# A change to a kernel

A Trainium2 kernel in raw Bass. Each change is traced through the code before it is run; then its result is given, and at the end why.

## The inputs

From the reference program:

~~~python
D_MODEL = 1024
BATCH = 1
SEQ = 256
DEPTH = 2
N_MIXERS = 2
N_CONV_LAYERS = (DEPTH + 1) // 2
N_POOL_LAYERS = DEPTH // 2
CONV_WIDTH = 3
POOL_WINDOWS = (2, 4, 8, 16)
N_POOL_GROUPS = len(POOL_WINDOWS)
POOL_GROUP_W = D_MODEL // N_POOL_GROUPS
N_KEYS = 128
N_EXPERTS = N_KEYS * N_KEYS
PEER_HEADS = 8
PEER_TOPK = 16
D_QUERY = 256
D_HALF = D_QUERY // 2
TOK_CHUNK = 128
N_MOD = 6
EPS = 1e-6
kernel_name = "hybrid_shortconv_pool_peer_adaln"
_drawn_inputs = setup_inputs
def setup_inputs(seed: int = 0) -> dict:
    key = jax.random.key(seed)
    ks = jax.random.split(key, 20)
    D = D_MODEL
    nrm = lambda k, shape, s: jax.random.normal(k, shape, jnp.float32) * s
    inv = D ** -0.5
    return {
        "x": nrm(ks[0], (BATCH, SEQ, D), 1.0),
        "c": nrm(ks[1], (BATCH, D), 1.0),
        "norm1_g": 1.0 + nrm(ks[2], (DEPTH, D), 0.05),
        "norm2_g": 1.0 + nrm(ks[3], (DEPTH, D), 0.05),
        "w_mod": nrm(ks[4], (DEPTH, D, N_MOD * D), 0.5 * inv),
        "b_mod": nrm(ks[5], (DEPTH, N_MOD * D), 0.02),
        "conv_w_in": nrm(ks[6], (N_CONV_LAYERS, D, 3 * D), inv),
        "conv_w": nrm(ks[7], (N_CONV_LAYERS, CONV_WIDTH, D), CONV_WIDTH ** -0.5),
        "conv_w_out": nrm(ks[8], (N_CONV_LAYERS, D, D), inv),
        "pool_w_in": nrm(ks[9], (N_POOL_LAYERS, D, D), inv),
        "pool_w_grp": nrm(ks[10], (N_POOL_LAYERS, N_POOL_GROUPS, POOL_GROUP_W, POOL_GROUP_W), POOL_GROUP_W ** -0.5),
        "pool_scale": 1.0 + nrm(ks[11], (N_POOL_LAYERS, D), 0.1),
        "pool_w_out": nrm(ks[12], (N_POOL_LAYERS, D, D), inv),
        "peer_w_q": nrm(ks[13], (DEPTH, D, PEER_HEADS * D_QUERY), inv),
        "peer_k1": nrm(ks[14], (DEPTH, N_KEYS, D_HALF), D_HALF ** -0.5),
        "peer_k2": nrm(ks[15], (DEPTH, N_KEYS, D_HALF), D_HALF ** -0.5),
        "peer_u": nrm(ks[16], (DEPTH, N_EXPERTS, D), inv),
        "peer_v": nrm(ks[17], (DEPTH, N_EXPERTS, D), 0.5),
        "final_g": 1.0 + nrm(ks[18], (D,), 0.05),
    }
def setup_inputs(seed=0):
    import zlib
    import numpy as np
    out = dict(_drawn_inputs(seed))
    spreads = {}
    factors = {}
    for name, (base, spread) in spreads.items():
        noise = np.random.default_rng([zlib.crc32(name.encode()), seed]).standard_normal(out[name].shape)
        drawn = base * np.exp(spread * noise) if base else spread * noise
        out[name] = __import__('jax').numpy.asarray(drawn.astype(out[name].dtype))
    for name, factor in factors.items():
        out[name] = (out[name] * factor).astype(out[name].dtype)
    return out
~~~

## The kernel

This version passes the check below. Parts that the changes do not touch are left out, as marked.

~~~python
from contextlib import ExitStack
import concourse.bass as bass
from concourse import mybir
F32 = mybir.dt.float32
F32R = mybir.dt.float32r
BF16 = mybir.dt.bfloat16
U32 = mybir.dt.uint32
ALU = mybir.AluOpType
ACT = mybir.ActivationFunctionType
AX_X = mybir.AxisListType.X
P = 128
D = 1024
DC = D // P
T = 256
TC = T // P
LAYERS = 2
NEXT = 5
MODS = 6
HEADS = 8
KEYS = 128
TOPK = 16
HALF = KEYS // 2
EPS = 1e-6
RING = 4
AHEAD = 3
# ... lines 26 to 28 left out
SET = 8
SETS = P // SET
PAIRS = SET // 2
TURN = 76
FIRST_SET = 80
BANKS = 4
FOLDS = BANKS + KEYS - FIRST_SET
PARTS = 3
CHUNK = 1024
CHUNKS = KEYS * P // CHUNK
WRING = 4
WTILES = 2
# ... lines 41 to 51 left out
HEAD = [(1, 0, 1), (1, 1, 1), (1, 2, 2), (1, 4, 2), (1, 6, 2), (0, 0, 2), (0, 2, 2), (0, 4, 2), (0, 6, 1), (0, 7, 1)]
# ... lines 53 to 56 left out
    for layer, runs in enumerate(STREAM):
# ... lines 58 to 61 left out
class Steps:
    def __init__(self, eng, sem):
        self.eng, self.sem, self.n = eng, sem, 0
# ... lines 65 to 70 left out
    def link(self, ins):
        self.need(self.did(ins))
def program(nc, small, x_in, k_t, w_mod, conv_in, conv_out, query, up, down, pool_in, pool_group, pool_out,
            x_spill, out):
    AT, TILES = places()
    tiles_of = {("conv_in", 0): conv_in, ("conv_out", 0): conv_out, ("pool_in", 1): pool_in,
                ("pool_group", 1): pool_group, ("pool_out", 1): pool_out}
    for layer in range(LAYERS):
        for name, src in (("query", query), ("up", up), ("down", down)):
            tiles_of[name, layer] = src[layer]
    with ExitStack() as ctx:
        def sb(name, shape, dt):
            return ctx.enter_context(nc.sbuf_tensor(name, shape, dt))
        def sem(name):
            return ctx.enter_context(nc.semaphore(name))
        A = sb("acts", [P, KEYS * T], F32)
        raw = sb("raw", [P, RING, D], F32)
        high = [sb(f"high{s}", [P, DC, P], F32R) for s in range(RING)]
        low = [sb(f"low{s}", [P, DC, P], F32R) for s in range(RING)]
        mov = sb("mov", [P, DC, 2, T], F32R)
        mov_h, mov_l = mov[:, :, 0], mov[:, :, 1]
# ... lines 92 to 94 left out
        cact = sb("cact", [P, DC], F32)
        ctmp = sb("ctmp", [P, DC], F32)
        ones = sb("ones", [P, P], F32)
        eps = sb("eps", [P, 1], F32)
        warm = sb("warm", [P, 1], F32)
        zeros = sb("zeros", [P, P], BF16)
        added = sb("added", [P, T], F32)
        GT0, DEST = added[:, 0:P], added[:, P:T].bitcast(U32)
        tok = sb("tok", [P, 1], F32)
# ... lines 104 to 119 left out
        macc = part(4096, MODS * D).rearrange("p (m n) -> p m n", m=MODS)
        keys = part(15360, 2 * P).rearrange("p (s n) -> p s n", s=2)
        B0 = HALF * T
        mhead = part(B0, 2 * DC * D).rearrange("p (m k n) -> p m k n", m=2, k=DC)
# ... lines 124 to 145 left out
        SC = part(o, T)
# ... lines 147 to 163 left out
        ps = psum("ps", 2)
        gp = psum("gp", 2)
        acc = psum("acc", 4)
        raw_full = [sem(f"raw_full{s}") for s in range(RING)]
        high_ready = sem("high_ready")
        low_ready = sem("low_ready")
        product = sem("product")
# ... lines 171 to 176 stand in the diff
        mtile_in = [sem(f"mtile_in{n}") for n in range(2)]
        shift2_in = [sem(f"shift2_in{n}") for n in range(2)]
        shift2_used = sem("shift2_used")
        mtile_used = sem("mtile_used")
        next_in = [sem(f"next_in{n}") for n in range(NEXT)]
        next_used = sem("next_used")
# ... lines 183 to 188 stand in the diff
        cexp = sem("cexp")
        x_ready = sem("x_ready")
        warmed = sem("warmed")
        sq_done, stat_done, sd_done = sem("sq_done"), sem("stat_done"), sem("sd_done")
# ... lines 193 to 195 left out
        soft_in, soft_exp = sem("soft_in"), sem("soft_exp")
        picked, landed, weighed = sem("picked"), sem("landed"), sem("weighed")
# ... lines 198 to 201 left out
        scattered, weighted = sem("scattered"), sem("weighted")
        wh_ready, wl_ready = sem("wh_ready"), sem("wl_ready")
# ... lines 204 to 212 left out
        def tile_row(s):
            return raw[:, s]
        def flat(t):
            return t[:].rearrange("p a b -> p (a b)")
        def side(m):
            return acc[:, m % 4] if m % 4 < 2 else ps[:, m % 4 - 2]
# ... lines 219 to 224 stand in the diff
            sp.sem_inc(mtile_used, 2)
            sp.sem_inc(next_used, NEXT)
            sp.dma_start(sm[:], small).then_inc(small_in, 16)
            def load(layer, name, j, s):
                n0 = AT[layer, name]
                static = isinstance(j, int)
                if not static or n0 + j >= RING:
                    sp.wait_ge(low_ready, j + (n0 - RING + 1))
                src = tiles_of[name, layer]
                src = src[j] if static else src[bass.ds(j, 1)].rearrange("a p n -> (a p) n")
                sp.dma_start(tile_row(s), src).then_inc(raw_full[s], 16)
            def load_mod(layer, m, k, t, slot):
                sp.wait_ge(mtile_used, t + 1)
                sp.dma_start(mtile[:, slot], w_mod[layer, k * P:(k + 1) * P, m * D:(m + 1) * D]
                             ).then_inc(mtile_in[slot], 16)
            for n, (m, k, ks) in enumerate(HEAD):
                if n == 2:
                    sp.dma_start(A[:, 0:DC * T], x_in).then_inc(x_in_s, 16)
                if n == len(HEAD) - 2:
                    load(0, "conv_in", 0, 0)
                sp.dma_start(mhead[:, m, k:k + ks],
                             w_mod[0, k * P:(k + ks) * P, m * D:(m + 1) * D].rearrange("(k p) n -> p k n", p=P)
                             ).then_inc(mhead_in[n], 16)
# ... lines 248 to 250 left out
            for t in range(1, 32):
# ... lines 252 to 255 left out
                for u in range(2 * DC):
                    if behind[u] == t:
                        load_mod(0, *mods[u], u, u % 2)
# ... lines 259 to 264 stand in the diff
                                 ).then_inc(shift2_in[n % 2], 16)
            def run(layer, name, tiles, first=0):
                with sp.Fori(0, tiles // RING) as i:
                    for s in range(RING):
                        load(layer, name, i * RING + (first + s), s)
            def clear(layer, at):
                cols = bass.ds(at, CHUNK) if not isinstance(at, int) else slice(at, at + CHUNK)
                sp.dma_start(rows[layer][:, cols], nothing).then_inc(zeroed[layer], 16)
            sp.wait_ge(const_ready, 5)
            for layer in range(LAYERS):
# ... lines 275 to 278 left out
                for j in range(16):
                    load(layer, "query", j, j % RING)
                    if j % 2:
                        k = j // 2
                        if layer == 0:
                            sp.wait_ge(shift2_used, k + 1)
                        else:
                            sp.wait_ge(z_ready, DC)
# ... lines 287 to 310 left out
                else:
                    sp.dma_start(keys, k_t[1]).then_inc(keys_in, 16)
                    def next_mod(i, q):
                        sp.wait_ge(next_used, i * NEXT + (q + 1))
# ... lines 315 to 317 left out
                    for q in range(8):
                        if q >= RING:
                            load(0, "down", HALF + q, q % RING)
                        if q < NEXT:
                            sp.wait_ge(next_used, q + 1)
                            sp.dma_start(ntile[:, q], w_mod[1, 0:P, q * D:(q + 1) * D]).then_inc(next_in[q], 16)
# ... lines 324 to 328 left out
            for n in range(4):
                sp.wait_ge(xr_done, 4 * DC + 2 * n + 2)
                sp.dma_start(out[:, 2 * n * T:(2 * n + 2) * T],
                             A[:, B0 + 2 * n * T:B0 + (2 * n + 2) * T]).then_inc(stored, 16)
            sp.wait_ge(stored, 4 * 16)
        @block.gpsimd
        def _(pool):
            nc.gpsimd.memset(ones[:], 1.0).then_inc(const_ready, 1)
            nc.gpsimd.memset(eps[:], EPS).then_inc(const_ready, 1)
            nc.gpsimd.memset(zeros[:], 0.0).then_inc(const_ready, 1)
            nc.gpsimd.memset(macc[:, 2:MODS].rearrange("p m n -> p (m n)"), 0.0).then_inc(const_ready, 1)
            nc.gpsimd.memset(nothing, 0.0).then_inc(const_ready, 1)
            def add_gates(layer, p):
                pool.wait_ge(picked, layer * HEADS + p + 1)
                if layer or p:
                    pool.wait_ge(landed, 16 * TOPK * (layer * HEADS + p))
                for k in range(TOPK):
                    col = p * TOPK + k
# ... lines 347 to 353 stand in the diff
                n = WTILES * P
                at = i * (WRING * n) + s * n
                cols = bass.ds(at, n) if not isinstance(at, int) else slice(at, at + n)
                nc.gpsimd.dma_start(wt[s], rows[layer][:, cols]).then_inc(wt_in[s], 16)
            for layer in range(LAYERS):
                pool.wait_ge(zeroed[layer], 16 * CHUNKS)
                for p in range(HEADS):
                    add_gates(layer, p)
                pool.wait_ge(landed, 16 * TOPK * HEADS * (layer + 1))
                for s in range(WRING):
                    if s == 1:
                        pool.wait_ge(product, AT[layer, "down"] + RING)
# ... lines 366 to 370 left out
        def _(act):
            act.sem_inc(evac_act, 2)
            act.sem_inc(evac_dve, 2)
            def round_tile(n, s):
                act.wait_ge(product, n + 1)
                nc.scalar.activation(flat(high[s]), tile_row(s), ACT.Copy).then_inc(high_ready, 1)
            def arrived(k, s):
                act.wait_ge(raw_full[s], k * 16)
            def ahead(i, n0, s):
# ... lines 380 to 390 stand in the diff
            def load_table(func):
                warm_count[0] += 1
                nc.scalar.activation(warm[:], eps[:], func).then_inc(warmed, 1)
                act.wait_ge(warmed, warm_count[0])
            warm_count = [0]
            def square(c):
                nc.scalar.activation(sq[:, c], X[:, c], ACT.Square).then_inc(sq_done, 1)
            def norm(k):
# ... lines 399 to 409 left out
                if k == 0:
                    for n in range(AHEAD):
                        arrived(1, n)
                        nc.scalar.activation(flat(high[n]), tile_row(n), ACT.Copy).then_inc(high_ready, 1)
                shift = mod[:, (3 * (k % 2)) * DC:(3 * (k % 2) + 1) * DC]
                act.wait_ge(mod_taken, (2, 5, 7, 8)[k])
# ... lines 416 to 442 left out
            for layer in range(LAYERS):
# ... lines 444 to 463 left out
                for s in range(RING):
                    ahead(0, n0, s)
                    if s < 2:
                        act.wait_ge(product, n0 + s + 1 + RING)
                        nc.scalar.activation(A[:, B1 + s * T:B1 + (s + 1) * T], ps[:, s, 0:T], ACT.Copy
                                             ).then_inc(evac_act, 1)
# ... lines 470 to 476 left out
                act.wait_ge(evac_act, 2 + layer * (16 + KEYS) + 16)
                act.wait_ge(spilled, 16 * (layer + 1))
                n0 = AT[layer, "up"]
                def gelu(i, first, s):
                    ahead(i, n0 + first, s)
                    act.wait_ge(product, i * RING + (n0 + first + s + 1 + RING))
                    nc.scalar.activation(A[:, bass.ds(i * (RING * T) + (first + s) * T, T)],
                                         ps[:, s % 2, 0:T], ACT.Gelu).then_inc(evac_act, 1)
                def gelus(first, trips):
                    with act.Fori(0, trips) as i:
                        for s in range(RING):
                            gelu(i, first, s)
                for n in range(8):
                    gelu(0, n - n % RING, n % RING)
                    act.wait_ge(score_done, 8 * layer + n + 1)
                    if n == 0:
# ... lines 493 to 512 stand in the diff
                    return A[:, bass.ds(i * (RING * T) + (FIRST_SET + s) * T, T)]
                def gelu_sum(i, s):
                    act.wait_ge(folded, i * RING + (k0 + s + 1))
                    nc.scalar.activation(place(i, s), place(i, s), ACT.Gelu).then_inc(evac_act, 1)
# ... lines 517 to 542 stand in the diff
                            ahead(i, n0 + first, s)
                            weight(i * RING + (first + s + AHEAD), (s + AHEAD) % RING, i * (RING // WTILES) + (first + s + AHEAD) // WTILES)
                    last = n0 + first + HALF - RING
                    if half == 1:
                        load_table(ACT.Sqrt)
                    ahead(0, last, 0)
                    weight(first + HALF - 1, RING - 1, (first + HALF - 1) // WTILES)
                    if half == 0:
# ... lines 551 to 571 left out
        def _(dve):
            steps = Steps(dve, step)
            did, need, link = steps.did, steps.need, steps.link
            def turn(v, n):
                return v.rearrange("p (r n) -> p r n", n=n)
            def rest_of(n):
                if n < TILES:
                    dve.wait_ge(high_ready, n + 1)
                    nc.vector.tensor_tensor(flat(low[n % RING]), tile_row(n % RING),
                                            flat(high[n % RING]).bitcast(F32), ALU.subtract).then_inc(low_ready, 1)
            def slot(n):
                rest_of(n + AHEAD)
            dve.wait_ge(cexp, 1)
# ... lines 585 to 590 stand in the diff
            link(nc.vector.tensor_copy(iota, twice))
            def add_mod(m, tile, k, first):
                c = cact[:, k:k + 1]
# ... lines 594 to 606 stand in the diff
                dve.wait_ge(msum_done, sums[0])
                for m in ms:
                    a, b = m * DC, (m + 1) * DC
                    bm = C_BM + layer * MODS * DC
                    ins = nc.vector.tensor_tensor(mod[:, a:b], gp[:, 1, a:b], sm[:, bm + a:bm + b], ALU.add)
                ins.then_inc(mod_taken, 1)
                dve.wait_ge(mod_taken, sums[0])
# ... lines 614 to 627 stand in the diff
                if k < 4:
                    scale = mod[:, (3 * (k % 2) + 1) * DC:(3 * (k % 2) + 2) * DC]
                    link(nc.vector.scalar_tensor_tensor(gs[:], scale, 1.0, sm[:, g0:g0 + DC], ALU.add, ALU.mult))
# ... lines 631 to 638 stand in the diff
                if k < 4:
                    shift = mod[:, (3 * (k % 2)) * DC:(3 * (k % 2) + 1) * DC]
                def scaled(c):
                    dst = xr[:, c] if k < 4 else A[:, B0 + c * T:B0 + (c + 1) * T]
                    nc.vector.scalar_tensor_tensor(dst, X[:, c], weight[:, c:c + 1], gp[:, 0, T:2 * T], ALU.mult,
                                                   ALU.mult).then_inc(xr_done, 1)
                def rest(c):
                    moved[0] += 1
                    dve.wait_ge(mh_done, moved[0])
                    nc.vector.scalar_tensor_tensor(mov_l[:, c], xr[:, c], shift[:, c:c + 1],
                                                   mov_h[:, c].bitcast(F32), ALU.add,
# ... lines 650 to 655 stand in the diff
                    rest_of(1)
                if k == 2:
                    rest_of(AT[1, "pool_in"] + 2)
                if k < 4:
                    for c in range(DC):
                        rest(c)
                if k == 0:
                    rest_of(2)
            moved = [0]
            def split_z(c0=0, c1=DC):
                for c in range(c0, c1):
                    moved[0] += 1
                    dve.wait_ge(mh_done, moved[0])
                    nc.vector.tensor_tensor(mov_l[:, c], Z[:, c], mov_h[:, c].bitcast(F32),
                                            ALU.subtract).then_inc(ml_done, 1)
            def bank(n0, j):
                slot(n0 + j)
                dve.wait_ge(product, n0 + j + 1 + RING)
                return ps[:, j % 2, 0:T]
            def use_mtile(m, k, t, slot_):
                dve.wait_ge(mtile_in[slot_], t)
                add_mod(m, mtile[:, slot_], k, False).then_inc(mtile_used, 1)
            def residual(n0, layer):
                t0 = layer * (DC - 2)
                def add_squares(c):
# ... lines 681 to 683 left out
                    nc.vector.tensor_tensor(total, sq[:, 0] if c == 1 else total, sq[:, c],
                                            ALU.add).then_inc(total_done, 1)
# ... lines 686 to 699 left out
            def retrieval(layer, n0):
                tile = [0]
                def beside():
                    slot(n0 + tile[0])
                    tile[0] += 1
# ... lines 705 to 713 left out
                def numbers(p):
                    cols = slice(2 * p * TOPK, 2 * (p + 1) * TOPK)
# ... lines 716 to 762 left out
                for p in range(DC):
# ... lines 764 to 819 left out
                    need(found)
                    sc = turn(SC, TOPK)[:, 2 * p:2 * p + 2]
                    nc.vector.tensor_tensor(sc, sc, RS[:, 2 * p:2 * p + 2].unsqueeze(2).broadcast_to([P, 2, TOPK]),
# ... lines 823 to 828 stand in the diff
                dve.wait_ge(picked, HEADS * (layer + 1))
                dve.sem_inc(pick_done, 1)
                while tile[0] < FIRST_SET:
                    beside()
                dve.sem_inc(folded, BANKS - 2)
                for n in (1, 0):
                    dve.wait_ge(evac_act, 2 + layer * (16 + KEYS) + 16 + FIRST_SET - n)
                    dve.sem_inc(folded, 1)
# ... lines 837 to 840 left out
                nc.vector.tensor_copy(idx1[:], gp[:, 0, 0:P]).then_inc(turned_out, 1)
                nc.vector.tensor_copy(idx2[:], gp[:, 0, P:2 * P]).then_inc(turned_out, 1)
# ... lines 843 to 845 left out
                nc.vector.tensor_tensor(rest, full, gate[:, :, 0], ALU.subtract).then_inc(turned_out, 1)
# ... lines 847 to 874 left out
            def weigh_first(layer, q):
                dve.wait_ge(wt_in[q % WRING], 16 * (layer * (GROUPS // WRING) + q // WRING + 1))
                a = A[:, WTILES * q * T:WTILES * (q + 1) * T].rearrange("p (g t) -> p g t", t=T)[:, :, 0:P]
                nc.vector.tensor_tensor(a, a, wt[q % WRING].rearrange("p (g t) -> p g t", t=P),
                                        ALU.mult).then_inc(weighed, 1)
# ... lines 880 to 890 left out
            for layer in range(LAYERS):
# ... lines 892 to 925 left out
                else:
# ... lines 927 to 929 left out
                    for g, w in enumerate(WINDOWS):
# ... lines 931 to 948 left out
                        nc.vector.tensor_tensor(z[:, :, 0:PAD], WS, u[:, :, PAD:2 * PAD],
                                                ALU.subtract).then_inc(z_ready, 2)
# ... lines 951 to 953 left out
                    for j in range(4):
# ... lines 955 to 957 left out
                        for c in range(2 * j, 2 * j + 2):
                            nc.vector.scalar_tensor_tensor(
                                mov_l[:, c], ps[:, j % 2, (c % 2) * T:(c % 2 + 1) * T], sm[:, C_PS + c:C_PS + c + 1],
                                mov_h[:, c].bitcast(F32), ALU.mult, ALU.subtract).then_inc(ml_done, 1)
                        dve.wait_ge(ml_done, moved[0])
                        dve.sem_inc(evac_dve, 1)
# ... lines 964 to 966 left out
                for j in range(16):
                    if j == 2:
                        dve.wait_ge(evac_act, 2 + layer * (16 + KEYS) + 2)
                    slot(AT[layer, "query"] + j)
                    if j >= 2:
                        fold(ps[:, j % 2], B1 + j * T).then_inc(evac_act, 1)
                    if j % 2:
                        k = j // 2
                        dve.wait_ge(gate2_in[k], (layer + 1) * 16)
# ... lines 976 to 981 stand in the diff
                hots(0, 1)
# ... lines 983 to 988 stand in the diff
                    if place == 4:
                        weigh(layer, 0, k)
                        weigh(layer, 0, k + 1)
                        k += 2
                    elif place == 5 and k < SETS:
# ... lines 994 to 1011 stand in the diff
                for j in range(HALF):
                    slot(n0 + j)
                    if j + AHEAD < HALF:
                        low_weight(j + AHEAD)
                    if j + 2 < GROUPS:
                        weigh_first(layer, j + 2)
# ... lines 1018 to 1021 left out
                for j in range(HALF - AHEAD):
# ... lines 1023 to 1025 left out
                    if layer == 0 and q < NEXT:
# ... lines 1027 to 1029 left out
                        add_mod(q, ntile[:, q], i, i == 0).then_inc(next_used, 1)
# ... lines 1031 to 1033 left out
                def add_to_x(c0):
                    for c in range(c0, c0 + DC // 2):
                        if c % 2 == 0:
                            dve.wait_ge(back, (layer * DC + c) // 2 + 1)
                        nc.vector.scalar_tensor_tensor(X[:, c], turned_back(c),
                                                       mod[:, 5 * DC + c:5 * DC + c + 1], X[:, c],
                                                       ALU.mult, ALU.add).then_inc(x_ready, 1)
# ... lines 1041 to 1044 left out
                for c in range(1, DC // 2):
# ... lines 1046 to 1048 left out
                    nc.vector.tensor_tensor(total, sq[:, 0] if c == 1 else total, sq[:, c],
                                            ALU.add).then_inc(half_done, 1)
                dve.wait_ge(product, n0 + KEYS + RING)
# ... lines 1052 to 1057 left out
        def _(pe):
            pe.sem_inc(product, RING)
            pe.wait_ge(const_ready, 3)
            sums = [0]
            def mod_products(m, c0=0, c1=DC):
                for c in range(c0, c1):
# ... lines 1064 to 1069 stand in the diff
                sums[0] += 1
                for m in ms:
                    ins = mod_products(m)
                ins.then_inc(msum_done, 1)
            def keep_warm(n):
                for _ in range(n):
                    nc.tensor.matmul(acc[:, 3, 0:P], zeros[:], zeros[:], start=True, stop=True)
            def token_sums(src, first, last):
# ... lines 1078 to 1090 left out
            def spread(k):
                for tc in range(TC):
                    pe.wait_ge(diag_done, TC * k + tc + 1)
# ... lines 1094 to 1099 left out
            def first_two(layer, name, evac, evac0):
                late = name == "conv_in"
                pe.wait_ge(low_ready, AT[layer, name] + (1 if late else 2))
# ... lines 1103 to 1111 left out
                if late:
                    pe.wait_ge(low_ready, AT[layer, name] + 2)
# ... lines 1114 to 1116 left out
                for c in range(DC + lag):
                    if c < DC:
                        moving(c)
                        ins = one(0, high, mov_l, c, False, c == DC - 1)
                        if c == DC - 1:
                            ins.then_inc(product, 1)
                    if c >= lag:
                        ins = one(1, high, mov_l, c - lag, False, c - lag == DC - 1)
                ins.then_inc(product, 1)
            def three(dst, s, c, mv, first, last, skip=False):
                for n, (w, m) in enumerate(((high, mov_h), (high, mov_l), (low, mov_h))):
# ... lines 1128 to 1134 stand in the diff
                for c in range(DC):
                    ins = nc.tensor.matmul(b[:, 0:T], low[s][:, c], mov_h[:, c], start=False,
                                           stop=(c == DC - 1), skip_group_check=True)
                return ins
            def project(layer, name, i, s, evac, evac0, last=False):
                pe.wait_ge(low_ready, i * RING + (AT[layer, name] + s + 1))
# ... lines 1141 to 1149 left out
                if last:
                    pe.wait_ge(freed, (layer + 1) * DC)
                    pe.sem_inc(product, 1)
                else:
                    ins.then_inc(product, 1)
            def run(layer, name, tiles, evac, evac0, behind_norm=False):
# ... lines 1156 to 1160 left out
                if n:
                    with pe.Fori(0, n) as i:
# ... lines 1163 to 1165 left out
                    project(layer, name, 0, s, evac, evac0, name == "conv_in" and s == tiles - 1)
                if name != "query":
                    moved[0] += 1
            for layer in range(LAYERS):
# ... lines 1170 to 1185 stand in the diff
                    for j in range(DC):
                        project(0, "conv_out", j // RING, j % RING, evac_dve, 24)
                        if j == 3:
                            pe.wait_ge(mtile_used, 2 + 2 * DC)
                            sum_mod((4,))
# ... lines 1191 to 1194 left out
                else:
                    pe.wait_ge(evac_act, 2 + out_act)
                    run(1, "pool_in", 8, evac_dve, 32, True)
                    sum_mod((2, 3))
                    for s in range(RING):
                        pe.wait_ge(low_ready, AT[1, "pool_group"] + s + 1)
# ... lines 1201 to 1206 left out
                        ins.then_inc(product, 1)
# ... lines 1208 to 1216 left out
                def up_tile(i, first, s, per=RING):
                    pe.wait_ge(low_ready, i * per + (n0 + first + s + 1))
                    pe.wait_ge(evac_act, i * per + (out_act + 16 + first + s + 1))
# ... lines 1220 to 1222 left out
                def scores(n):
# ... lines 1224 to 1226 left out
                    elif n == 1:
                        pe.wait_ge(mod_taken, sums[0])
# ... lines 1229 to 1235 left out
                def scatter(half, i, k, per=0):
                    k0 = (2 * layer + half) * SETS
                    u = k % 2
                    pe.wait_ge(hot1_ready, i * per + (k0 + k + 1))
                    for j in range(SET):
                        for n in range(PARTS):
                            ins = nc.tensor.matmul(gp[:, u, j * HALF:(j + 1) * HALF], hot2[:, u, j // 2, :, j % 2],
                                                   hot1[:, u, j // 2, n, :, j % 2], start=(n == 0),
                                                   stop=(n == PARTS - 1))
                    ins.then_inc(scattered, 1)
# ... lines 1246 to 1254 left out
                for j in range(TURN - RING, FIRST_SET):
                    up_tile(0, j - j % RING, j % RING)
                pe.wait_ge(pick_done, layer + 1)
                pe.wait_ge(score_out, 8 * (layer + 1))
                for dst, src in ((gp[:, 0, 0:P], EX[:, P:T]), (gp[:, 0, P:2 * P], EX[:, T + P:2 * T]),
                                 (gp[:, 1, 0:P], GT1)):
# ... lines 1261 to 1289 stand in the diff
                        return ins
# ... lines 1291 to 1306 stand in the diff
                                down_tile(i, s)
                        for s in range(RING):
                            down_tile(HALF // RING - 2, s)
                            if layer == 0 and s == 3:
                                pe.wait_ge(next_used, NEXT + NEXT * (DC - 1) + 2)
                                pe.wait_ge(weighted, 2 * SETS)
                                pe.wait_ge(mod_taken, sums[0])
# ... lines 1314 to 1318 left out
                def next_scale(c0, c1):
                    if layer == 0:
                        ins = mod_products(1, c0, c1)
                        if c1 == DC:
                            ins.then_inc(msum_done, 1)
# ... lines 1324 to 1332 left out
                for s in range(RING):
                    down_banks(s, (2, 3), s == RING - 1).then_inc(product, 1)
# ... lines 1335 to 1364 left out
        np.broadcast_to(np.arange(P, dtype=np.float32), (P, P)), np.eye(P, dtype=np.float32),
        np.broadcast_to(counts, (P, counts.size))], axis=1)
# ... lines 1367 to 1393 left out
~~~

## The check

Each version is built for the chip and then run in the instruction-level simulator with its race detector on. The run must end, and the outputs must be finite and agree with the reference within bounds. A version can fail by a data race, a semaphore race, a deadlock, NaN or inf, wrong values, a read of memory that it has not written, or a refusal by the build. The simulator fills memory that was never written with NaN and refuses most reads of bytes that still belong to an earlier tile.

## Change 1, to the kernel above

~~~diff
--- before.py
+++ after.py
@@ -171,6 +171,7 @@
         evac_dve = sem("evac_dve")
         evac_act = sem("evac_act")
         folded = sem("folded")
+        block_left = sem("block_left")
         half_out = sem("half_out")
         small_in, x_in_s, keys_in = sem("small_in"), sem("x_in_s"), sem("keys_in")
         mhead_in = [sem(f"mhead_in{n}") for n in range(len(HEAD))]
@@ -183,6 +184,7 @@
         gate2_in = [sem(f"gate2_in{n}") for n in range(DC)]
         gate2_used = sem("gate2_used")
         macc_done = sem("macc_done")
+        cact_ready = sem("cact_ready")
         msum_done = sem("msum_done")
         mod_taken = sem("mod_taken")
         const_ready = sem("const_ready")
@@ -219,6 +221,8 @@
         def turned_back(c):
             b = (ps, acc)[c // 4]
             return b[:, c % 4 // 2, (c % 2) * T:(c % 2 + 1) * T]
+        def came_with(m, k):
+            return next(n for n, (block_, k0, ks) in enumerate(HEAD) if block_ == m and k0 <= k < k0 + ks)
         block = ctx.enter_context(nc.Block())
         @block.sync
         def _(sp):
@@ -259,6 +263,7 @@
                 if t in shift2:
                     n = shift2[t]
                     sp.wait_ge(macc_done, 1)
+                    sp.wait_ge(msum_done, 1)
                     if n >= 2:
                         sp.wait_ge(shift2_in[n % 2], (n // 2) * 16)
                     sp.dma_start(mhead[:, 1, n], w_mod[0, n * P:(n + 1) * P, 3 * D:4 * D]
@@ -347,7 +352,7 @@
                     nc.gpsimd.indirect_dma_start(
                         table[layer], bass.IndirectOffsetOnAxis(ap=DEST[:, col:col + 1], axis=0),
                         GT0[:, col:col + 1], None,
-                        compute_op=ALU.add if p else ALU.bypass).then_inc(landed, 16)
+                        compute_op=ALU.add).then_inc(landed, 16)
             def fetch(layer, i, s, free):
                 if free is not None:
                     pool.wait_ge(weighed, free)
@@ -380,11 +385,6 @@
                 t = s + AHEAD
                 arrived(i + (n0 // RING + t // RING + 1), t % RING)
                 round_tile(i * RING + (n0 + t), t % RING)
-            def ahead8(i, n0, s):
-                t = s + AHEAD
-                arrived(i * 2 + (n0 // RING + t // RING + 1), t % RING)
-                act.wait_ge(product, i * 8 + (n0 + t + 1))
-                nc.scalar.activation(flat(high[t % RING]), tile_row(t % RING), ACT.Copy).then_inc(high_ready, 1)
             def second_half(i, n, bank_, to):
                 act.wait_ge(product, i * RING + (n + 1 + RING))
                 nc.scalar.activation(to, bank_[:, T:2 * T], ACT.Copy).then_inc(half_out, 1)
@@ -493,20 +493,15 @@
                         act.wait_ge(gate2_used, DC * (layer + 1))
                     nc.scalar.activation(S[:, n * 512:(n + 1) * 512], gp[:, n % 2, :], ACT.Copy
                                          ).then_inc(score_out, 1)
-                warm_count[0] += HEADS
-                with act.Fori(0, HEADS) as i:
-                    for j in range(8):
-                        if j == 2:
-                            act.wait_ge(soft_in, i + (HEADS * layer + 1))
-                            sc = A[:, bass.ds(i * (TC * TOPK) + o, TC * TOPK)]
-                            nc.scalar.activation(sc, sc, ACT.Exp).then_inc(soft_exp, 1)
-                            nc.scalar.activation(warm[:], eps[:], ACT.Gelu).then_inc(warmed, 1)
-                        ahead8(i, n0 + 8, j)
-                        act.wait_ge(product, i * 8 + (n0 + 8 + j + 1 + RING))
-                        nc.scalar.activation(A[:, bass.ds(i * (8 * T) + (8 + j) * T, T)],
-                                             ps[:, j % 2, 0:T], ACT.Gelu).then_inc(evac_act, 1)
-                act.wait_ge(warmed, warm_count[0])
-                gelus(8 + 8 * HEADS, (FIRST_SET - 8 - 8 * HEADS) // RING)
+                exps = {(HEADS + 1) * p + 11: p for p in range(HEADS)}
+                for j in range(8, FIRST_SET):
+                    if j in exps:
+                        p = exps[j]
+                        act.wait_ge(soft_in, HEADS * layer + p + 1)
+                        sc = SC[:, TC * p * TOPK:TC * (p + 1) * TOPK]
+                        nc.scalar.activation(sc, sc, ACT.Exp).then_inc(soft_exp, 1)
+                        load_table(ACT.Gelu)
+                    gelu(0, j - j % RING, j % RING)
                 act.wait_ge(turned, layer + 1)
                 k0 = layer * FOLDS + BANKS
                 def place(i, s):
@@ -517,26 +512,42 @@
                 for s in range(RING):
                     ahead(0, n0 + FIRST_SET, s)
                     second_half(0, n0 + FIRST_SET + s, side(s), A[:, (FIRST_SET + s) * T:(FIRST_SET + s + 1) * T])
-                trips = (KEYS - FIRST_SET) // RING - 1
+                trips = (KEYS - FIRST_SET) // RING - 2
                 with act.Fori(0, trips) as i:
                     for s in range(RING):
                         ahead(i, n0 + FIRST_SET + RING, s)
                         second_half(i, n0 + FIRST_SET + RING + s, side(s), place(i, RING + s))
                         gelu_sum(i, s)
-                for s in range(RING):
-                    act.wait_ge(folded, k0 + trips * RING + s + 1)
-                    h = A[:, (KEYS - RING + s) * T:(KEYS - RING + s + 1) * T]
+                def last_gelu(j):
+                    act.wait_ge(folded, k0 + j - FIRST_SET + 1)
+                    h = A[:, j * T:(j + 1) * T]
                     nc.scalar.activation(h, h, ACT.Gelu).then_inc(evac_act, 1)
-                n0 = AT[layer, "down"]
                 def weight(g, s, group):
                     act.wait_ge(weighed, group + (layer * GROUPS + 1))
                     nc.scalar.activation(mov_h[:, s], A[:, bass.ds(g * T, T)] if not isinstance(g, int)
                                          else A[:, g * T:(g + 1) * T], ACT.Copy).then_inc(wh_ready, 1)
+                for j in range(KEYS - RING, KEYS):
+                    if j == KEYS - 1:
+                        last_gelu(j - RING)
+                        act.wait_ge(weighted, (2 * layer + 1) * SETS)
+                        for s in range(2):
+                            act.wait_ge(block_left, layer * RING + s + 1)
+                            weight(s, s, 0)
+                    ahead(0, n0 + j - j % RING, j % RING)
+                    second_half(0, n0 + j, side(j), A[:, j * T:(j + 1) * T])
+                    if j < KEYS - 1:
+                        last_gelu(j - RING)
+                for j in range(KEYS - RING, KEYS):
+                    last_gelu(j)
+                n0 = AT[layer, "down"]
                 for half in range(2):
                     first = half * HALF
                     act.wait_ge(weighted, (2 * layer + half + 1) * SETS)
-                    for s in range(AHEAD):
-                        act.wait_ge(product, n0 + first + s + 1 + (RING - 1 - s if half == 0 else 0))
+                    for s in range(2 if half == 0 else 0, AHEAD):
+                        if half == 0:
+                            act.wait_ge(block_left, layer * RING + s + 1)
+                        else:
+                            act.wait_ge(product, n0 + first + s + 1)
                         weight(first + s, s, (first + s) // WTILES)
                     with act.Fori(0, HALF // RING - 1) as i:
                         for s in range(RING):
@@ -585,6 +596,7 @@
             link(nc.vector.tensor_scalar(ctmp[:], ctmp[:], 1.0, None, ALU.add))
             link(nc.vector.reciprocal(ctmp[:], ctmp[:]))
             link(nc.vector.tensor_tensor(cact[:], ctmp[:], sm[:, C_C:C_C + DC], ALU.mult))
+            dve.sem_inc(cact_ready, 1)
             link(nc.vector.tensor_tensor(own, eye, sm[:, C_IOTA:C_IOTA + KEYS], ALU.mult))
             link(nc.vector.tensor_reduce(tok[:], own, AX_X, ALU.add))
             link(nc.vector.tensor_copy(twice, sm[:, C_IOTA:C_IOTA + KEYS].unsqueeze(2).broadcast_to([P, KEYS, 2])))
@@ -594,13 +606,10 @@
                 if first:
                     return nc.vector.tensor_scalar(macc[:, m], tile, c, None, ALU.mult)
                 return nc.vector.scalar_tensor_tensor(macc[:, m], tile, c, macc[:, m], ALU.mult, ALU.add)
-            def head_mod(m):
-                for n, (block_, k0, ks) in enumerate(HEAD):
-                    if block_ == m:
-                        dve.wait_ge(mhead_in[n], 16)
-                        for k in range(k0, k0 + ks):
-                            link(add_mod(m, mhead[:, m, k], k, k == 0))
-                dve.sem_inc(macc_done, 1)
+            def head_mod(m, ks, first):
+                for k in ks:
+                    dve.wait_ge(mhead_in[came_with(m, k)], 16)
+                    link(add_mod(m, mhead[:, m, k], k, first and k == ks[0]))
             sums = [0]
             def finish_mod(layer, ms):
                 sums[0] += 1
@@ -614,14 +623,15 @@
             def norm(k, shift_last=None):
                 g0 = (C_N1, C_N2)[k % 2] + (k // 2) * DC
                 if k == 0:
-                    head_mod(1)
+                    head_mod(1, (0, 1, 2, 3, 4, 5, 6), True)
+                    dve.sem_inc(macc_done, 1)
                 dve.wait_ge(sd_done, k + 1)
                 link(nc.vector.reciprocal(rstd, sd))
                 for tc in range(TC):
                     nc.vector.tensor_scalar(diag[:, tc], eye, rstd[:, tc:tc + 1], None, ALU.mult
                                             ).then_inc(diag_done, 1)
                 if k == 0:
-                    head_mod(0)
+                    head_mod(0, (0,), True)
                     finish_mod(0, (1,))
                 if k == 2:
                     finish_mod(1, (0, 1))
@@ -631,8 +641,6 @@
                     weight = gs[:]
                 else:
                     weight = sm[:, C_FG:C_FG + DC]
-                if k == 0:
-                    rest_of(0)
                 if k == 2:
                     rest_of(AT[1, "pool_in"] + 1)
                 dve.wait_ge(spread_done, k + 1)
@@ -650,6 +658,9 @@
                                                    ALU.subtract).then_inc(ml_done, 1)
                 for c in range(DC):
                     if k == 0 and c == DC // 2:
+                        head_mod(0, (2, 3, 5, 7), False)
+                        dve.sem_inc(macc_done, 1)
+                        rest_of(0)
                         shift_last()
                     scaled(c)
                 if k == 0:
@@ -823,6 +834,7 @@
                                             ALU.subtract).then_inc(soft_in, 1)
                     for _ in before:
                         pass
+                    beside()
                     before = numbers(p)
                 for _ in before:
                     beside()
@@ -976,6 +988,12 @@
                         if k:
                             dve.wait_ge(gate2_used, DC * layer + k)
                         add_mod(5, mhead[:, 1, k], k, k == 0).then_inc(gate2_used, 1)
+                def low_weight(g):
+                    if g < KEYS:
+                        s = g % RING
+                        dve.wait_ge(wh_ready, g + (layer * KEYS + 1))
+                        nc.vector.tensor_tensor(mov_l[:, s], A[:, g * T:(g + 1) * T], mov_h[:, s].bitcast(F32),
+                                                ALU.subtract).then_inc(wl_ready, 1)
                 n0 = AT[layer, "up"]
                 retrieval(layer, n0)
                 hots(0, 0)
@@ -983,6 +1001,10 @@
                 dve.wait_ge(evac_act, 2 + layer * (16 + KEYS) + 16 + HALF)
                 k = 0
                 for j in range(FIRST_SET, KEYS):
+                    if j == KEYS - 1:
+                        weigh_first(layer, 0)
+                        for g in range(2):
+                            low_weight(g)
                     slot(n0 + j)
                     fold(side(j - FIRST_SET), j * T).then_inc(folded, 1)
                     place = (j - FIRST_SET) % 6
@@ -994,18 +1016,9 @@
                         hots(0, k)
                     elif place == 0 and 0 < k < SETS:
                         hots(0, k + 1)
-                weigh_first(layer, 0)
                 n0 = AT[layer, "down"]
-                def low_weight(g):
-                    if g < KEYS:
-                        s = g % RING
-                        dve.wait_ge(wh_ready, g + (layer * KEYS + 1))
-                        nc.vector.tensor_tensor(mov_l[:, s], A[:, g * T:(g + 1) * T], mov_h[:, s].bitcast(F32),
-                                                ALU.subtract).then_inc(wl_ready, 1)
-                for g in range(AHEAD):
-                    if g == WTILES:
-                        weigh_first(layer, 1)
-                    low_weight(g)
+                weigh_first(layer, 1)
+                low_weight(2)
                 hots(1, 0)
                 hots(1, 1)
                 dve.wait_ge(evac_act, 2 + (layer + 1) * (16 + KEYS))
@@ -1064,6 +1077,20 @@
                     ins = nc.tensor.matmul(gp[:, 1, m * DC + c:m * DC + c + 1], macc[:, m, c * P:(c + 1) * P],
                                            ones[:, 0:1], start=True, stop=True)
                 return ins
+            def head_products(m, ks):
+                for n, k in enumerate(ks):
+                    pe.wait_ge(mhead_in[came_with(m, k)], 16)
+                    for c in range(DC):
+                        nc.tensor.matmul(gp[:, 1, m * DC + c:m * DC + c + 1], mhead[:, m, k, c * P:(c + 1) * P],
+                                         cact[:, k:k + 1], start=(n == 0 and c == 0), stop=False,
+                                         skip_group_check=True)
+                    keep_warm(3)
+            def sum_head(m):
+                for c in range(DC):
+                    ins = nc.tensor.matmul(gp[:, 1, m * DC + c:m * DC + c + 1], macc[:, m, c * P:(c + 1) * P],
+                                           ones[:, 0:1], start=False, stop=True, skip_group_check=True)
+                sums[0] += 1
+                ins.then_inc(msum_done, 1)
             def sum_mod(ms):
                 if sums[0]:
                     pe.wait_ge(mod_taken, sums[0])
@@ -1128,7 +1155,16 @@
                     ins = nc.tensor.matmul(dst, w[s][:, c], m[:, mv], start=(first and n == 0),
                                            stop=(last and n == 2), skip_group_check=skip)
                 return ins
-            def side_by_side(b, s):
+            def side_by_side(b, s, freeing=False):
+                for c in range(DC if freeing else 0):
+                    nc.tensor.matmul(b, high[s][:, c], flat(mov[:, c]), start=(c == 0),
+                                     stop=(c == DC - 1), skip_group_check=True)
+                    ins = nc.tensor.matmul(b[:, 0:T], low[s][:, c], mov_h[:, c], start=False,
+                                           stop=(c == DC - 1), skip_group_check=True)
+                    if c < RING:
+                        ins.then_inc(block_left, 1)
+                if freeing:
+                    return ins
                 for c in range(DC):
                     nc.tensor.matmul(b, high[s][:, c], flat(mov[:, c]), start=(c == 0),
                                      stop=(c == DC - 1), skip_group_check=True)
@@ -1170,16 +1206,20 @@
                 out_act = layer * (16 + KEYS)
                 if layer == 0:
                     square_sums(0, 0, DC)
+                    keep_warm(36)
+                    pe.wait_ge(cact_ready, 1)
+                    head_products(1, (7,))
                     pe.wait_ge(macc_done, 1)
-                    sum_mod((1,))
+                    sum_head(1)
                 spread(2 * layer)
                 if layer == 1:
                     keep_warm(13)
                 if layer == 0:
-                    keep_warm(80)
+                    pe.wait_ge(mod_taken, sums[0])
+                    head_products(0, (1, 4, 6))
                     pe.wait_ge(macc_done, 2)
-                    sum_mod((0,))
-                    keep_warm(20)
+                    sum_head(0)
+                    keep_warm(8)
                     run(0, "conv_in", 24, evac_dve, 0, True)
                     pe.wait_ge(mtile_used, 2 + 2 * DC - 1)
                     sum_mod((2,))
@@ -1261,29 +1301,31 @@
                     ins = nc.tensor.transpose(dst, src, eye)
                 ins.then_inc(turned, 1)
                 moved[0] += 1
-                with pe.Fori(0, (KEYS - FIRST_SET) // 12) as i:
+                def late_tile(i, s, freeing=False):
+                    pe.wait_ge(low_ready, i * 12 + (n0 + FIRST_SET + s + 1))
+                    pe.wait_ge(folded, i * 12 + (layer * FOLDS + s + 1))
+                    side_by_side(side(s), s % RING, freeing).then_inc(product, 1)
+                    if s % 6 == 3:
+                        scatter(0, i, s // 6 * 2, 4)
+                        scatter(0, i, s // 6 * 2 + 1, 4)
+                trips = (KEYS - FIRST_SET) // 12 - 1
+                with pe.Fori(0, trips) as i:
                     for s in range(12):
-                        pe.wait_ge(low_ready, i * 12 + (n0 + FIRST_SET + s + 1))
-                        pe.wait_ge(folded, i * 12 + (layer * FOLDS + s + 1))
-                        side_by_side(side(s), s % RING).then_inc(product, 1)
-                        if s % 6 == 3:
-                            scatter(0, i, s // 6 * 2, 4)
-                            scatter(0, i, s // 6 * 2 + 1, 4)
+                        late_tile(i, s)
+                for s in range(12):
+                    late_tile(trips, s, s == 11)
                 if layer == 1:
                     pe.wait_ge(x_ready, DC)
                 pe.wait_ge(folded, (layer + 1) * FOLDS - 2)
-                for b in range(4):
-                    for q in range(4):
-                        nc.tensor.matmul(acc[:, b, q * P:(q + 1) * P], zeros[:], zeros[:], start=(q == 0),
-                                         stop=False, skip_group_check=True)
                 n0 = AT[layer, "down"]
                 for half in range(2):
-                    def down_banks(s, banks, closing):
+                    def down_banks(s, banks, closing, opening=False):
                         for b in banks:
                             tok = slice(b % 2 * P, (b % 2 + 1) * P)
                             cols = slice(b // 2 * 512, (b // 2 + 1) * 512)
                             for n, (v, w) in enumerate(((high, mov_h), (low, mov_h), (high, mov_l))):
-                                ins = nc.tensor.matmul(acc[:, b, :], w[:, s, tok], flat(v[s])[:, cols], start=False,
+                                ins = nc.tensor.matmul(acc[:, b, :], w[:, s, tok], flat(v[s])[:, cols],
+                                                       start=(opening and n == 0),
                                                        stop=(closing and n == 2), skip_group_check=True)
                             if closing and b < 3:
                                 ins.then_inc(acc_done, 1)
@@ -1291,16 +1333,21 @@
                     def arrived(i, s, per=RING):
                         pe.wait_ge(low_ready, i * per + (n0 + half * HALF + s + 1))
                         pe.wait_ge(wl_ready, i * per + (layer * KEYS + half * HALF + s + 1))
-                    def down_tile(i, s, per=RING):
+                    def down_tile(i, s, per=RING, opening=False):
                         arrived(i, s, per)
-                        down_banks(s % RING, range(4), False).then_inc(product, 1)
+                        down_banks(s % RING, range(4), False, opening).then_inc(product, 1)
                     if half == 0:
-                        with pe.Fori(0, HALF // 8) as i:
+                        for s in range(8):
+                            down_tile(0, s, 8, s == 0)
+                            if s == 1:
+                                scatter(1, 0, 0, 2)
+                                scatter(1, 0, 1, 2)
+                        with pe.Fori(0, HALF // 8 - 1) as i:
                             for s in range(8):
-                                down_tile(i, s, 8)
+                                down_tile(i, 8 + s, 8)
                                 if s == 1:
-                                    scatter(1, i, 0, 2)
-                                    scatter(1, i, 1, 2)
+                                    scatter(1, i, 2, 2)
+                                    scatter(1, i, 3, 2)
                     else:
                         with pe.Fori(0, HALF // RING - 2) as i:
                             for s in range(RING):
~~~

### Trace

1. Hunks in order.
- New semaphores `block_left`, `cact_ready`; helper `came_with(m, k)`.
- SP: the `mhead[:, 1, n]` reload also waits `msum_done` 1.
- Pool: the scatter always uses `ALU.add`.
- ACT: `ahead8` and the head `Fori` become an unrolled `j` in 8..79 with exps at `(HEADS+1)*p+11`.
- ACT: late loop has 10 trips; tiles 124..127 are unrolled; weights 0 and 1 move before tile 127's second half.
- DVE: `cact_ready` increment; `head_mod` takes `ks`; `rest_of(0)` moves later; one more `beside()` per head; `weigh_first(layer, 0)` and `low_weight` 0, 1 move to `j == KEYS - 1`.
- PE: `head_products`, `sum_head`, `side_by_side(freeing)`, `late_tile`; zero matmuls on `acc` go, `opening` comes; first eight down tiles are peeled.

2. Scatter. For p = 0 the add needs defined zeros. `pool.wait_ge(zeroed[layer], 16 * CHUNKS)` precedes all heads; CHUNKS = 16384/1024 = 16, one DMA of 16 per `clear`. Could two of the 16 unfenced adds of a head hit one element? One head's 16 picks are distinct experts for a token, and heads p ≥ 1 already depended on that; heads are separated by `landed`. The Trainium skill's DMA page warns that accumulates beside other accesses of the same bytes lose data; the waits on `zeroed` and `landed` keep such accesses apart. Closed.

3. Which k goes where in modulation. Block 1: DVE 0..6, PE 7. Block 0: DVE 0, then 2, 3, 5, 7; PE 1, 4, 6. All eight occur once in each. `macc[:, 0]` is not memset by Pool (`macc[:, 2:MODS]`), but k = 0 goes in with `first=True`; the later call passes `first=False`. `macc[:, 1]` starts at k = 0. `came_with(1, 7)` gives entry 4, (1, 6, 2); `came_with(0, 7)` gives 9. Both engines wait `mhead_in[...]` 16. `cact` is linked before `dve.sem_inc(cact_ready, 1)`, and PE waits it.

4. PSUM flags. `start=(n == 0 and c == 0)` on `gp[:, 1]`: by the skill's PSUM page this clears the bits of the entire bank, and later columns without start overwrite once, then add. For m = 1: columns 8..15, k = 7 written, `sum_head` adds the 7-term sum. For m = 0: three k's accumulate into columns 0..7, then `sum_head(0)`. Does the m = 0 clear harm m = 1? PE first waits `mod_taken` at `sums[0]` = 1, and `finish_mod(0, (1,))` raises that only on its last read. No bank conflict there. DVE reaches that finish after `diag`, and PE's `spread` needs only `diag_done`; no cycle. Where `token_sums` writes is left out; the old `sum_mod((1,))` also wrote `gp[:, 1]` at that place without a wait on the statistics, so the same bank relation is unchanged. `keep_warm(36)` writes `acc[:, 3]` earlier than before; whether the sums lie there is in left-out lines.

5. Is `mhead[:, 1, 7]` overwritten while PE reads it? `sp.wait_ge(msum_done, 1)` comes from `sum_head`'s last matmul, later on PE than the reads; matmuls complete in order. Closed. The other reader, DVE, is covered by `macc_done` 1.

6. ACT head loop against DVE `beside`. Exp tiles are 11, 20, ..., 74; old ones were 10 + 8p. Before exp p, ACT has rounded up tiles to 9p + 13, so DVE may make at most 9p + 11 `beside` calls before `soft_in` p; the old limit was 8p + 10. The limit grows by p + 1 while the added calls before that point number p. Opposite side: to reach exp p ACT needs gelu 9p + 10, hence low tile 9p + 10, hence 9p + 8 calls before DVE waits for exp p; old need 8p + 7. Growth p + 1. The added `beside()` stands after `soft_in` of head p and before `numbers(p)` is made, so p + 1 extra calls exist by the time that generator is consumed. It matches exactly. The total must stay at or below 80 with 8 more; the yields of `numbers` are left out, so that bound cannot be formed, though `while tile[0] < FIRST_SET` absorbs a smaller total. `load_table` waits each `warmed` count; 8 calls replace the old 8.

7. Late tiles on ACT. Loop: second halves 84..123, gelus 80..119. Then 124, 125, 126 with gelus 120, 121, 122; at 127 gelu 123, weights, then second half 127; then gelus 124..127. Each tile once. `folded` threshold for j = 124: k0 + 45, equal to the old `trips * RING + s + 1` = 44 + 1. Down rounding continues with tile 130 at j = 127.

8. Is there a cycle at tile 127? PE tile 127 is i = 3, s = 11: waits `folded` 36 + 12 = 48, which is fold 123 (4 + 44), and low 127, made by `slot` at j = 124 from ACT's rounding at 124. So PE starts without ACT's or DVE's step 127. ACT's `weighted` wait of 16 sets: `place == 4` last occurs at j = 126, giving weigh 14 and 15; PE scatters 14 and 15 after s = 9, tile 125. That fold at 126 needs second half 126, issued earlier. ACT then waits `weighed` 1, which DVE raises by `weigh_first(layer, 0)` at the head of j = 127. `wt_in[0]` comes from Pool fetch s = 0; only s = 1 waits for the up products. DVE `low_weight` 0, 1 wait `wh_ready` 1, 2, then `slot` needs rounding 130, which ACT issues after the weights. ACT's rounding 130 needs tile 126's product. The chain is acyclic.

9. `mov` overwrite. `weight` 0 writes `mov_h[:, 0]` after `block_left` 1, raised by the second matmul of c = 0 of tile 127; every read of `mov[:, 0]` by that tile, including `mov_l`, is done. DVE's `mov_l` write follows through `wh_ready`. Slots 2 (`block_left` 3) and 3 (rounding down tile 3 waits tile 127's product) follow likewise. Four increments per layer match `layer * RING`. Product still rides on c = 7, which has no other increment.

10. DVE afterwards: `weigh_first(layer, 1)` needs fetch s = 1, gated by `product` of all up tiles, which PE supplies. ACT gelus 124..127 need fold 127, issued before it. `low_weight(2)` needs weight 2: `block_left` 3, `weighed` 2. `weigh_first(0)` reads tiles 0, 1, covered by the earlier `evac_act` wait to HALF.

11. `acc` opening. Down tile 0 uses `start` with n = 0 on all 512 columns of each bank, replacing the zero fill; later tiles pass False, both halves accumulate. Banks 0 and 1 last held tiles 124, 125; the `folded` wait of 52 − 2 is fold 125. Peeled tiles 0..7 take sets 0, 1; seven trips take tiles 8..63 and sets 2..15; thresholds `i*8 + 8 + s + 1` and slots `(8+s)%4` agree.

12. Forecast: no fault is found on the printed lines. The riskiest new access is the write of `mov_h[:, 0:2]` while tile 127 runs, closed by `act.wait_ge(block_left, layer * RING + s + 1)`. Remaining doubt lies in the unseen `beside` total and in the bank of the token sums. A pass is expected.

Verdict before the run: it passes the check (chance of passing: 84 in 100).

### Result

The version passed the check. It also gave the right result on a Trainium2 chip.

## Why change 1 passed

A near version deadlocked:

~~~text
DeadlockException: Deadlock detected!
simulate(): machine quiescent with 42 timeline(s) still parked — deadlock:
  core 0 I-10866: parked on SemWait { wait: SyncWait { sync_type: semaphore, id: 182, ant_name: Some("wl_ready"), wait_mode: sem_ge_imm, wait_value: Some(1), wait_reg: None }, receive_overhead_ns: 29 }
  core 0 I-14294: parked on SemWait { wait: SyncWait { sync_type: semaphore, id: 105, ant_name: Some("low_ready"), wait_mode: sem_ge_reg, wait_value: None, wait_reg: Some("SP_tmp_402") }, receive_overhead_ns: 0 }
[cut]
~~~

From that version to this one:

~~~diff
--- before.py
+++ after.py
@@ -1002,9 +1002,9 @@
                 k = 0
                 for j in range(FIRST_SET, KEYS):
-                    slot(n0 + j)
                     if j == KEYS - 1:
                         weigh_first(layer, 0)
                         for g in range(2):
                             low_weight(g)
+                    slot(n0 + j)
                     fold(side(j - FIRST_SET), j * T).then_inc(folded, 1)
                     place = (j - FIRST_SET) % 6
~~~

The change could most easily have broken at DVE's turn `j == KEYS - 1`.

ACT there issues `last_gelu(j - RING)`, waits for `weighted`, then calls `weight(s, s, 0)`. That call waits on `weighed`. Only afterwards does ACT call `ahead(0, n0 + j - j % RING, j % RING)`, which rounds tile 130, counted from the up start. DVE raises `weighed` in `weigh_first(layer, 0)`. Its `slot(n0 + j)` waits, through `rest_of(n + AHEAD)`, for that same tile 130 on `high_ready`. The passing order puts `weigh_first` and the two `low_weight` calls before `slot(n0 + j)`, so the chain runs DVE, ACT, DVE without a loop.

The near version calls `slot(n0 + j)` first. DVE then waits for ACT's rounding, and ACT waits for DVE's `weighed`. `low_weight(0)` never runs. The message shows a timeline parked on `wl_ready` at value 1. That is likely PE in `arrived` for the first down tile of layer 0, a victim of the cycle. The park on `low_ready` is likely SP's ring loading. The DVE and ACT waits are not in the printed part of the message.

The deciding rule comes from the code: two engines must not each put the wait before the increment that the other needs. PE does not close a loop, since its tile 127 needs only fold 123 and low tile 127.

The trace in hindsight. Step 8 decided it: it puts `weigh_first` at the head of turn 127 and has `slot` need "rounding 130, which ACT issues after the weights". That is exactly the order the near version reverses. 

Step 12 names the `mov_h[:, 0:2]` write as the riskiest access, while the near version failed on the order in step 8.

Step 6 rested on left-out lines: the yields of `numbers` and the place of the `soft_exp` wait. Step 4 left open the bank of the token sums. The pass settles both doubts for this version in the simulator, and the correct chip run agrees.

To carry over. When work is moved ahead of the last turn of a loop shared by two engines, write out both engines' order in that turn and check that they do not each wait for the other, for instance inside a helper like `slot`, before giving the increment the other needs first.
